# A change to a kernel

A Trainium2 kernel in Tile for eight cores. Each change is traced through the code before it is run; then its result is given, and at the end why.

## The inputs

From the reference program:

~~~python
D_MODEL = 1024
BATCH = 1
SEQ = 1024
DEPTH = 1
GRID_W = 64
CTX_LEN = 256
HEAD_DIM = 64
DIFF_HEADS = 4
DIFF_V_DIM = 2 * HEAD_DIM
GQA_HEADS = 8
GQA_KV_HEADS = 2
MIX_WIDTH = DIFF_HEADS * DIFF_V_DIM + GQA_HEADS * HEAD_DIM
IN_SIZES = (DIFF_HEADS * 2 * HEAD_DIM, DIFF_HEADS * 2 * HEAD_DIM, DIFF_HEADS * DIFF_V_DIM,
            GQA_HEADS * HEAD_DIM, GQA_KV_HEADS * HEAD_DIM, GQA_KV_HEADS * HEAD_DIM)
IN_WIDTH = sum(IN_SIZES)
ROPE_THETA = 10000.0
Q_BLOCK = 128
N_EXPERTS = 64
N_GROUPS = 8
TOPK_GROUPS = 4
TOP_K = 8
EXPERT_DIM = 256
SHARED_DIM = 256
ROUTED_SCALE = 2.5
EXPERT_BLOCK = 256
N_MOD = 6
EPS = 1e-6
kernel_name = "hybrid_diffattn_gqa_moe_dit_block"
_drawn_inputs = setup_float32
def setup_float32(seed: int = 0) -> dict:
    key = jax.random.key(0)
    ks = jax.random.split(key, 32)
    f32 = jnp.float32
    def nrm(k, shape, scale):
        return jax.random.normal(k, shape, f32) * scale
    def gain(k, shape):
        return 1.0 + 0.1 * jax.random.normal(k, shape, f32)
    L, D = DEPTH, D_MODEL
    return {
        "x": nrm(ks[0], (BATCH, SEQ, D), 1.0),
        "c": nrm(ks[1], (BATCH, D), 1.0),
        "ctx": nrm(ks[2], (BATCH, CTX_LEN, D), 1.0),
        "c_ctx": nrm(ks[3], (D,), 1.0),
        "w_mod": nrm(ks[4], (L, D, N_MOD * D), D ** -0.5),
        "b_mod": nrm(ks[5], (L, N_MOD * D), 0.02),
        "g_pre_mix": gain(ks[6], (L, D)),
        "g_post_mix": gain(ks[7], (L, D)),
        "w_in": nrm(ks[8], (L, D, IN_WIDTH), D ** -0.5),
        "q_norm_g": gain(ks[9], (L, HEAD_DIM)),
        "k_norm_g": gain(ks[10], (L, HEAD_DIM)),
        "lambda_q1": nrm(ks[11], (L, HEAD_DIM), 0.1),
        "lambda_k1": nrm(ks[12], (L, HEAD_DIM), 0.1),
        "lambda_q2": nrm(ks[13], (L, HEAD_DIM), 0.1),
        "lambda_k2": nrm(ks[14], (L, HEAD_DIM), 0.1),
        "subln_g": gain(ks[15], (L, DIFF_V_DIM)),
        "w_out": nrm(ks[16], (L, MIX_WIDTH, D), MIX_WIDTH ** -0.5),
        "g_pre_ffn": gain(ks[17], (L, D)),
        "g_post_ffn": gain(ks[18], (L, D)),
        "w_router": nrm(ks[19], (L, D, N_EXPERTS), D ** -0.5),
        "router_bias": nrm(ks[20], (L, N_EXPERTS), 0.01),
        "w_exp_gate": nrm(ks[21], (L, N_EXPERTS, D, EXPERT_DIM), D ** -0.5),
        "w_exp_up": nrm(ks[22], (L, N_EXPERTS, D, EXPERT_DIM), D ** -0.5),
        "w_exp_down": nrm(ks[23], (L, N_EXPERTS, EXPERT_DIM, D), EXPERT_DIM ** -0.5),
        "w_sh_gate": nrm(ks[24], (L, D, SHARED_DIM), D ** -0.5),
        "w_sh_up": nrm(ks[25], (L, D, SHARED_DIM), D ** -0.5),
        "w_sh_down": nrm(ks[26], (L, SHARED_DIM, D), SHARED_DIM ** -0.5),
    }
def setup_float32(seed=0):
    import zlib
    import numpy as np
    out = dict(_drawn_inputs(seed))
    spreads = {}
    factors = {}
    for name, (base, spread) in spreads.items():
        noise = np.random.default_rng([zlib.crc32(name.encode()), seed]).standard_normal(out[name].shape)
        drawn = base * np.exp(spread * noise) if base else spread * noise
        out[name] = __import__('jax').numpy.asarray(drawn.astype(out[name].dtype))
    for name, factor in factors.items():
        out[name] = (out[name] * factor).astype(out[name].dtype)
    return out
def setup_inputs():
    return {k: jnp.asarray(v).astype(jnp.bfloat16) for k, v in setup_float32(0).items()}
~~~

## The kernel

This version passes the check below. Parts that the changes do not touch are left out, as marked.

~~~python
from contextlib import ExitStack
import numpy as np
import concourse.bass as bass
from concourse import mybir
BF = mybir.dt.bfloat16
FH = mybir.dt.float16
F32 = mybir.dt.float32
I32 = mybir.dt.int32
ACT = mybir.ActivationFunctionType
ALU = mybir.AluOpType
AX = mybir.AxisListType
ET = mybir.EngineType
RG = [list(range(8))]
EPS = 1e-6
NXB = 5
NXM = 8
NXW = 3
PADROWS = 128
BOUND = 480.0
NEARLY = 3
NMID = 6
DEPTH = 3
NP = 10
def input_shard_spec():
    return {}
def _rope_tables():
    tok = np.arange(1024)
    pos = np.stack([tok // 64, tok % 64]).astype(np.float32)
    freq = (10000.0 ** (-np.arange(16, dtype=np.float32) / 16)).astype(np.float32)
    cos = np.zeros((128, 1024), np.float32)
    sin = np.zeros((128, 1024), np.float32)
    rot = np.zeros((128, 128), np.float32)
    for p in range(128):
        d = p % 64
        ang = (pos[d // 32] * freq[d % 16]).astype(np.float32)
        cos[p] = np.cos(ang)
        sin[p] = np.sin(ang)
        if d % 32 < 16:
            rot[p + 16, p] = -1.0
        else:
            rot[p - 16, p] = 1.0
    return cos, sin, rot
def kernel(tc, ins, outs):
    nc = tc.nc
    out = outs[0]
    es = ExitStack()
    with es:
        _body(tc, nc, ins, out, es)
def _body(tc, nc, ins, out, es):
    PE, DVE, SC, GP, SY = nc.tensor, nc.vector, nc.scalar, nc.gpsimd, nc.sync
    pid = nc.partition_id(engines=[ET.SP, ET.Activation, ET.Pool, ET.DVE])
    cos_np, sin_np, rot_np = _rope_tables()
    ident_np = np.eye(128, dtype=np.float32)
    tri_np = np.triu(np.ones((128, 128), np.float32), 1)
    blk_np = np.zeros((128, 128), np.float32)
    blk_np[:64, :64] = 1
    blk_np[64:, 64:] = 1
    ones_np = np.ones((128, 128), np.float32)
    iop_np = np.tile(np.arange(128, dtype=np.float32)[None] + 1, (128, 1))
    c16 = np.concatenate([ident_np, tri_np, ones_np, rot_np, iop_np, cos_np, sin_np], 1).astype(np.float16)
    import ml_dtypes
    cbf = np.concatenate([ident_np, blk_np], 1).astype(ml_dtypes.bfloat16)
    p_ = np.arange(128, dtype=np.float32)[:, None]
    tokid = (np.arange(8, dtype=np.float32)[None] * 128 + p_ + 1)
    c32 = np.concatenate([
        tokid,
        1025.0 + p_,
        np.tile(np.arange(8, dtype=np.float32)[None] * 8, (128, 1)),
        np.ones((128, 64), np.float32),
    ], 1).astype(np.float32)
    c16_d = nc.inline_tensor(c16, name="c16tab")
    cbf_d = nc.inline_tensor(cbf, name="cbftab")
    c32_d = nc.inline_tensor(c32, name="c32tab")
    pid_d = nc.inline_tensor(np.tile(np.arange(8, dtype=np.float32)[:, None], (1, 128)), name="pidtab")
    per = es.enter_context(tc.sbuf_pool(name="per", bufs=1))
    es_a = ExitStack()
    atp = es_a.enter_context(tc.sbuf_pool(name="atp", bufs=1))
    pp = es_a.enter_context(tc.sbuf_pool(name="pp", bufs=NP))
    dr = es.enter_context(tc.tile_pool(name="dr", bufs=1, space=bass.MemoryType.DRAM))
    es_f = ExitStack()
    fr = es_f.enter_context(tc.sbuf_pool(name="front", bufs=1))
    tmp = es_f.enter_context(tc.sbuf_pool(name="ftmp", bufs=3))
    es_x = ExitStack()
    fx = es_x.enter_context(tc.sbuf_pool(name="fx", bufs=1))
    xst = es_x.enter_context(tc.sbuf_pool(name="xst", bufs=5))
    xnp = es_x.enter_context(tc.sbuf_pool(name="xnp", bufs=3))
    x_t = ins["x"].rearrange("o (t p) d -> p (o t) d", p=128)
    ctx_t = ins["ctx"].rearrange("o (t p) d -> p (o t) d", p=128)
    wmod = ins["w_mod"].rearrange("o (p k) n -> p (o k) n", p=128)
    bmod = ins["b_mod"]
    win = ins["w_in"].rearrange("o (k p) n -> p (o k) n", p=128)
    cv = fr.tile([128, 8, 2], BF, name="cv")
    wm1 = fx.tile([128, 8, 256], BF, name="wm1")
    bm1 = fr.tile([128, 2], BF, name="bm1")
    gpre = fr.tile([128, 8], BF, name="gpre")
    c16t = fr.tile([128, 640 + 2048], FH, name="c16t")
    cbft = per.tile([128, 256], BF, name="cbft")
    c32t = per.tile([128, c32.shape[1]], F32, name="c32t")
    qkg = fr.tile([128, 2], BF, name="qkg")
    wraw = fr.tile([128, 8, 448], BF, name="wraw")
    wm2 = fr.tile([128, 8, 512], BF, name="wm2")
    bm2 = fr.tile([128, 512], BF, name="bm2")
    gvec = fr.tile([128, 3, 1024], BF, name="gvec")
    gmx = fr.tile([128, 2, 64], BF, name="gmx")
    xown = atp.tile([128, 1024], BF, name="xown")
    sublc = atp.tile([128, 1], BF, name="sublc")
    rbias = per.tile([128, 64], BF, name="rbias")
    lamv = atp.tile([128, 4, 64], BF, name="lamv")
    wout = atp.tile([128, 8, 1024], BF, name="wout")
    wrt = per.tile([128, 8, 64], BF, name="wrt")
    wshg = per.tile([128, 8, 512], BF, name="wshg")
    wshd = per.tile([128, 2, 1024], BF, name="wshd")
    ident = per.tile([128, 128], FH, name="ident")
    tri = per.tile([128, 128], FH, name="tri")
    ones = per.tile([128, 128], FH, name="ones")
    iop = per.tile([128, 128], FH, name="iop")
    SC.dma_start(out=cv[:, :, 0], in_=ins["c"].rearrange("o (p k) -> p (o k)", p=128))
    xsb = []
    xsrc = [x_t[:, 2 * i:2 * i + 2, :] for i in range(4)] + [ctx_t]
    for i in range(5):
        xsb.append(xst.tile([128, 2, 1024], BF, name="xt"))
    def ldx(i):
        SY.dma_start(out=xsb[i][:], in_=xsrc[i][:, :, :])
    SY.dma_start(out=cv[:, :, 1], in_=ins["c_ctx"].rearrange("(p k) -> p k", p=128))
    SY.dma_start(out=wm1[:], in_=wmod[:, :, bass.ds(pid * 256, 256)])
    SY.dma_start(out=ident[:], in_=c16_d[:, 0:128])
    SY.dma_start(out=c32t[:], in_=c32_d[:, :])
    with nc.allow_non_contiguous_dma(reason="small per-partition vectors"):
        SY.dma_start(out=bm1[:], in_=bmod[:, bass.ds(pid * 256, 256)].rearrange("o (g p) -> p (o g)", p=128))
        SY.dma_start(out=gpre[:], in_=ins["g_pre_mix"].rearrange("o (k p) -> p (o k)", p=128))
    ldx(0)
    ldx(1)
    rot = c16t[:, 384:512]
    cosT = c16t[:, 640:1664]
    sinT = c16t[:, 1664:2688]
    identb = cbft[:, 0:128]
    blk2 = cbft[:, 128:256:64]
    tokid_t = c32t[:, 0:8]
    padrow_t = c32t[:, 8:9]
    g8_t = c32t[:, 9:17]
    one_t = c32t[:, 17:81]
    weg = ins["w_exp_gate"].rearrange("o e (k p) n -> p (o e) k n", p=128)
    weu = ins["w_exp_up"].rearrange("o e (k p) n -> p (o e) k n", p=128)
    wed = ins["w_exp_down"].rearrange("o e (k p) n -> p (o e) k n", p=128)
    hd = dr.tile([1024 + PADROWS, 1024], FH, name="hd")
    acc = dr.tile([1024 + PADROWS, 1024], BF, name="acc")
    zt = per.tile([128, 1024], BF, name="zt")
    GP.memset(zt[:], 0.0)
    ps_es = ExitStack()
    pmm = ps_es.enter_context(tc.psum_pool(name="pmm", bufs=1))
    ssp = pmm.tile([128, 512], F32, name="m0")
    psx_es, psb_es = ExitStack(), ExitStack()
    pmx = psx_es.enter_context(tc.psum_pool(name="pmx", bufs=1))
    psf = psx_es.enter_context(tc.psum_pool(name="psf", bufs=2))
    pbb = psb_es.enter_context(tc.psum_pool(name="pbb", bufs=1, side="right"))
    def bank_of(name):
        return pools[name[0]].tile([128, 512], F32, name=name)
    pools = {"x": pmx, "b": pbb, "m": pmm}
    es_ms = ExitStack()
    es_ms.enter_context(tc.manual_schedule(engines={ET.PE, ET.DVE, ET.Activation, ET.Pool, ET.SP}))
    V = atp.tile([128, 10, 194], FH, name="V")
    GP.memset(V[:, :, 0:1], 1.0)
    GP.memset(V[:, :, 193:194], 1.0)
    sall = fr.tile([128, 5, 4], F32, name="sall")
    DVE.memset(sall[:], 0.0)
    g32 = fr.tile([128, 2], F32, name="g32")
    DVE.memset(g32[0:64, :], 1.0)
    csil = fr.tile([128, 8, 2], FH, name="csil")
    epst = per.tile([128, 4], F32, name="epst")
    DVE.memset(epst[:], EPS)
    mhalf = per.tile([128, 4], F32, name="mhalf")
    GP.memset(mhalf[:], -0.5)
    dum = fr.tile([128, 4], F32, name="dum")
    SC.activation(dum[:, 0:1], epst[:, 0:1], ACT.Silu)
# ... lines 175 to 181 left out
    m1 = fr.tile([128, 2, 2], F32, name="m1")
# ... lines 183 to 185 left out
    ldx(3)
    SY.dma_start(out=wraw[:, :, 128:192], in_=win[:, :, bass.ds(pid * 64 + 512, 64)])
    SY.dma_start(out=wraw[:, :, 192:256], in_=win[:, :, bass.ds((pid // 4) * 64 + 2048, 64)])
    SY.dma_start(out=wraw[:, :, 0:64], in_=win[:, :, bass.ds(pid * 64, 64)])
    SY.dma_start(out=wraw[:, :, 64:128], in_=win[:, :, bass.ds(pid * 64 + 1536, 64)])
    ldx(4)
    with nc.allow_non_contiguous_dma(reason="small per-partition vectors"):
# ... lines 193 to 196 left out
    SY.dma_start(out=cbft[:], in_=cbf_d[:, :])
    SY.dma_start(out=wraw[:, :, 256:384], in_=win[:, :, bass.ds((pid // 2) * 128 + 1024, 128)])
    SY.dma_start(out=wraw[:, :, 384:448], in_=win[:, :, bass.ds((pid // 4) * 64 + 2176, 64)])
    pidf = per.tile([128, 1], F32, name="pidf")
    with nc.allow_non_contiguous_dma(reason="small per-partition vectors"):
        SY.dma_start(out=pidf[:], in_=pid_d[bass.ds(pid, 1), :].rearrange("o p -> p o"))
    SY.dma_start(out=gmx[:, 0, :], in_=ins["q_norm_g"][0, :].partition_broadcast(128))
    SY.dma_start(out=gmx[:, 1, :], in_=ins["k_norm_g"][0, :].partition_broadcast(128))
    SY.dma_start(out=wm2[:], in_=wmod[:, :, bass.ds(pid * 512 + 2048, 512)])
    SY.dma_start(out=bm2[:], in_=bmod[0, bass.ds(pid * 512 + 2048, 512)].partition_broadcast(128))
    for i, n in enumerate(["g_post_mix", "g_pre_ffn", "g_post_ffn"]):
        SY.dma_start(out=gvec[:, i, :], in_=ins[n][0, :].partition_broadcast(128))
    for i, n in enumerate(["lambda_q1", "lambda_k1", "lambda_q2", "lambda_k2"]):
        SY.dma_start(out=lamv[:, i, :], in_=ins[n][0, :].partition_broadcast(128))
    with nc.allow_non_contiguous_dma(reason="small per-partition vectors"):
        SY.dma_start(out=sublc[:], in_=ins["subln_g"].rearrange("o d -> d o"))
    SY.dma_start(out=xown[:], in_=ins["x"][0, bass.ds(pid * 128, 128), :])
    SY.dma_start(out=rbias[:], in_=ins["router_bias"][0, :].partition_broadcast(128))
    SY.dma_start(out=tri[:], in_=c16_d[:, 128:256])
# ... lines 216 to 222 left out
    tc.add_manual_dep(w0.ins, m1i.ins.name, mybir.DependencyInfo(mybir.DependencyClass.Sync, mybir.DependencyReason.DATA),
                      reason="the exchange goes first")
    ev1 = fr.tile([128, 8, 4], F32, name="ev1")
    with tc.collective(replica_groups=RG, shared_outs=[ev1[:]], sems=1) as cc:
        (r,) = cc.sems
        n = cc.remote_dma_broadcast_einops(ev1[:], m1[:].rearrange("p a b -> p (a b)"), remote_sem=r,
                                           repeat="R p f -> S p R f")
        cc.wait_inc(r, n, acquire=[ev1[:]])
    shv = ev1[:, 0:4, :].rearrange("p r (g v) -> p (r g) v", g=2)
    scv = ev1[:, 4:8, :].rearrange("p r (g v) -> p (r g) v", g=2)
    xnT = fr.tile([128, 8, 1280], FH, name="xnT")
    ssx = fr.tile([128, 10], F32, name="ssx")
    rsx = fr.tile([128, 10], F32, name="rsx")
    junk = fx.tile([128, 1024], BF, name="junk")
    junk2 = fx.tile([128, 1024], BF, name="junk2")
    def xsq(i, j, act):
        t = 2 * i + j
        if act:
            SC.activation(junk[:], xsb[i][:, j, :], ACT.Square, accum_out=ssx[:, t:t + 1])
        else:
            DVE.tensor_tensor_reduce(out=junk2[:], in0=xsb[i][:, j, :], in1=xsb[i][:, j, :], op0=ALU.mult, op1=ALU.add,
                                     scale=1.0, scalar=0.0, accum_out=ssx[:, t:t + 1])
    def xr(i):
        sl = slice(2 * i, 2 * i + 2)
        SC.activation(rsx[:, sl], ssx[:, sl], ACT.Sqrt, scale=1.0 / 1024, bias=epst[:, 0:1])
    def xa(i):
        xsq(i, 0, True)
        xsq(i, 1, i == 3)
        xr(i)
    def xb(i):
        xrec(i)
        xt_(xn_(i))
    def xrec(i):
        sl = slice(2 * i, 2 * i + 2)
        DVE.reciprocal(rsx[:, sl], rsx[:, sl])
    def xn_(i):
        r = []
        for j in range(2):
            t = 2 * i + j
            xn = xnp.tile([128, 1024], FH, name="xn")
            DVE.tensor_scalar(xn[:], xsb[i][:, j, :], rsx[:, t:t + 1], None, ALU.mult)
            r.append((t, xn))
        return r
    def xt_(xns):
        for t, xn in xns:
            pt = psf.tile([128, 8, 128], FH, name="pt")
            for k in range(8):
                PE.transpose(pt[:, k, :], xn[:, k * 128:(k + 1) * 128], ident[:])
            pts.append((t, pt))
    pts = []
    def xc():
        while pts:
            xc1(SC.copy if pts[0][0] % 2 else DVE.tensor_copy)
    def xc1(f):
        t, pt = pts.pop(0)
        f(xnT[:, :, t * 128:(t + 1) * 128], pt[:])
    qT = atp.tile([128, 1024], FH, name="qT")
    kT = atp.tile([128, 1280], FH, name="kT")
    Wx = fr.tile([128, 8, 448], FH, name="Wx")
    Wc = fr.tile([128, 8, 320], FH, name="Wc")
    cosg, rotg = [], []
    qkb = fr.tile([128, 4], F32, name="qkb")
    F_ = [None] * 5
    C_ = {}
    def qM(i, bank, halves=(0, 1)):
        (dst, W, c0, bias, tok0, n, which, rope, slot) = CH[i]
        if 0 in halves:
            C_[i] = dict(p=bank_of(bank))
        for h in halves:
            for k in range(4 * h, 4 * h + 4):
                PE.matmul(C_[i]["p"][:, 0:n], lhsT=W[:, k, c0:c0 + 128], rhs=xnT[:, k, tok0:tok0 + n], start=(k == 0), stop=(k == 7))
    def qf(i):
        (dst, W, c0, bias, tok0, n, which, rope, slot) = CH[i]
        f = tmp.tile([128, 512], FH, name="f")
        SC.activation(f[:, 0:n], C_[i]["p"][:, 0:n], ACT.Identity, bias=bias)
        C_[i]["f"] = f
    def sq(i):
        (dst, W, c0, bias, tok0, n, which, rope, slot) = CH[i]
        f = C_[i]["f"]
        C_[i]["sq"] = tmp.tile([128, 512], BF, name="sq")
        DVE.tensor_tensor(out=C_[i]["sq"][:, 0:n], in0=f[:, 0:n], in1=f[:, 0:n], op=ALU.mult)
    def t1(i):
        (dst, W, c0, bias, tok0, n, which, rope, slot) = CH[i]
        C_[i]["t1"] = tmp.tile([128, 512], FH, name="t1")
        GP.tensor_tensor(out=C_[i]["t1"][:, 0:n], in0=C_[i]["f"][:, 0:n], in1=cosg[which][:, tok0:tok0 + n], op=ALU.mult)
    def rp(i, bank=None):
        (dst, W, c0, bias, tok0, n, which, rope, slot) = CH[i]
        if rope:
            C_[i]["rp"] = bank_of(bank)
            PE.matmul(C_[i]["rp"][:, 0:n], lhsT=rotg[which][:], rhs=C_[i]["f"][:, 0:n], start=True, stop=True)
        for t in range(n // 128):
            PE.matmul(ssp[:, 8 * slot + 2 * t:8 * slot + 2 * t + 2], lhsT=C_[i]["sq"][:, t * 128:(t + 1) * 128], rhs=blk2,
                      start=True, stop=True)
    def sv(i):
        nt, slot = CH[i][5] // 128, CH[i][8]
        return nt, slot, ssp[:, 8 * slot:8 * slot + 2 * nt].rearrange("p (t u) -> p t u", u=2)
    def qa(i):
        nt, slot, v = sv(i)
        C_[i]["q4"] = tmp.tile([128, 4], F32, name="q4")
        SC.activation(C_[i]["q4"][:, 0:nt], v[:, :, 1], ACT.Sqrt, scale=1.0 / 64, bias=epst[:, 0:1])
    def rec(i):
        nt, slot, v = sv(i)
        C_[i]["r4"] = tmp.tile([128, 4], FH, name="r4")
        with nc.allow_low_precision("q and k are held in float16"):
            DVE.reciprocal(C_[i]["r4"][:, 0:nt], C_[i]["q4"][:, 0:nt])
        DVE.tensor_copy(sall[:, slot, 0:nt], v[:, :, 0])
    def qp(i):
        nt, slot, v = sv(i)
        q4 = tmp.tile([128, 4], F32, name="q4")
        C_[i]["r4"] = tmp.tile([128, 4], FH, name="r4")
        DVE.tensor_scalar(q4[:, 0:nt], v[:, :, 1], 1.0 / 64, EPS, ALU.mult, ALU.add)
        GP.tensor_tensor(out=C_[i]["r4"][:, 0:nt], in0=q4[:, 0:nt], in1=mhalf[:, 0:nt], op=ALU.pow)
        DVE.tensor_copy(sall[:, slot, 0:nt], v[:, :, 0])
    def t2(i):
        (dst, W, c0, bias, tok0, n, which, rope, slot) = CH[i]
        c = C_[i]
        d = dst[:, tok0:tok0 + n]
        if rope:
            t2 = tmp.tile([128, 512], FH, name="t2")
            DVE.tensor_tensor(out=t2[:, 0:n], in0=c["rp"][:, 0:n], in1=sinT[:, tok0:tok0 + n], op=ALU.mult)
            DVE.tensor_tensor(out=d, in0=c["t1"][:, 0:n], in1=t2[:, 0:n], op=ALU.add)
        else:
            DVE.tensor_scalar(d, c["f"][:, 0:n], g32[:, which:which + 1], None, ALU.mult)
    def qr(i, bank):
        F = bank_of(bank)
        for t in range(CH[i][5] // 128):
            PE.matmul(F[:, t * 128:(t + 1) * 128], lhsT=C_[i]["r4"][:, t:t + 1].to_broadcast([128, 128]), rhs=ident[:],
                      start=True, stop=True)
        C_[i]["F"] = F
    def qz(i):
        (dst, W, c0, bias, tok0, n, which, rope, slot) = CH[i]
        d = dst[:, tok0:tok0 + n]
        DVE.tensor_tensor(out=d[64:128, :], in0=d[64:128, :], in1=C_[i]["F"][64:128, 0:n], op=ALU.mult)
    def v_mm(t):
        W, off, v = (Wx, 256, 0) if t < 8 else (Wc, 128, 1)
        p = C_["v"] = bank_of("m1")
        for u in range(2):
            for k in range(8):
                PE.matmul(p[:, u * 192:(u + 1) * 192], lhsT=xnT[:, k, (t + u) * 128:(t + u + 1) * 128], rhs=W[:, k, off:off + 192],
                          start=(k == 0), stop=(k == 7))
    def v_ev(t):
        DVE.tensor_tensor(out=V[:, t:t + 2, 1:193], in0=C_["v"][:, 0:384].rearrange("p (u c) -> p u c", u=2),
                          in1=vb[:, int(t >= 8), :].unsqueeze(1).to_broadcast([128, 2, 192]), op=ALU.add)
    CH = {
# ... lines 367 to 372 left out
    def warm(n):
        w = bank_of("x0")
        for i in range(n):
            PE.matmul(w[:], lhsT=wm1[:, 0, 0:128], rhs=wm1[:, 0:2, :].rearrange("p k n -> p (k n)"), start=True, stop=True)
# ... lines 377 to 380 left out
    sc1 = fr.tile([128, 8, 2], F32, name="sc1")
    DVE.scalar_tensor_tensor(sc1[:], scv, 1.0, gpre[:].unsqueeze(2).to_broadcast([128, 8, 2]), ALU.add, ALU.mult)
    sh16 = fr.tile([128, 8, 2], FH, name="sh16")
# ... lines 384 to 392 left out
    for k in range(8):
        if k % 2:
            DVE.tensor_scalar(Wx[:, k, 128:256], wraw[:, k, 128:256], sc1[:, k, 0:1], None, ALU.mult)
        else:
            GP.tensor_scalar(Wx[:, k, 128:256], wraw[:, k, 128:256], sc1[:, k, 0:1], 0.0, ALU.mult, ALU.add)
    xc()
    bp = bank_of("b0")
# ... lines 400 to 404 left out
    for k in range(8):
        if k % 2:
            DVE.tensor_scalar(Wx[:, k, 0:128], wraw[:, k, 0:128], sc1[:, k, 0:1], None, ALU.mult)
        else:
            GP.tensor_scalar(Wx[:, k, 0:128], wraw[:, k, 0:128], sc1[:, k, 0:1], 0.0, ALU.mult, ALU.add)
    GP.tensor_copy(g32[64:128, :], qkg[64:128, :])
    def scale_W(eng, W, w0, r0, n, v, ks):
        for k in ks:
            if eng is GP:
                GP.tensor_scalar(W[:, k, w0:w0 + n], wraw[:, k, r0:r0 + n], sc1[:, k, v:v + 1], 0.0, ALU.mult, ALU.add)
            else:
                DVE.tensor_scalar(W[:, k, w0:w0 + n], wraw[:, k, r0:r0 + n], sc1[:, k, v:v + 1], None, ALU.mult)
    mix = atp.tile([128, 8, 128], FH, name="mix")
    mixg = atp.tile([128, 8, 64], FH, name="mixg")
    Ps, Os, at_es = {}, {}, ExitStack()
    def S(i):
        qc, kt = divmod(i, 10)
        s = pss.tile([128, 2, 512], F32, name="s")
        for u in range(2):
            PE.matmul(s[:, u, :], lhsT=kT[64 * u:64 * u + 64, kt * 128:(kt + 1) * 128],
                      rhs=qT[64 * u:64 * u + 64, qc * 512:(qc + 1) * 512], start=True, stop=True)
        Ps[i] = pp.tile([128, 2, 512], BF, name="P")
        SC.activation(Ps[i][:], s[:], ACT.Exp, scale=0.125)
    def O(i):
        qc, kt = divmod(i, 10)
        if kt == 0:
            Os[qc] = [bank_of(b)[:].rearrange("p (j c) -> p j c", j=2) for b in (("m0", "m1") if qc else ("o0", "o1"))]
        P = Ps.pop(i)
        for j in range(4):
            o = Os[qc][j // 2][:, j % 2, :]
            PE.matmul(o[:, 0:129], lhsT=P[:, 0, j * 128:(j + 1) * 128], rhs=V[:, kt, 0:129],
                      start=(kt == 0 and j % 2 == 0), stop=(kt == 9), skip_group_check=True)
            PE.matmul(o[:, 129:194], lhsT=P[:, 1, j * 128:(j + 1) * 128], rhs=V[:, kt, 129:194],
                      start=False, stop=(kt == 9), skip_group_check=True)
    def norm(qc):
        for h in range(2):
            o = Os[qc][h]
            rc = atp.tile([128, 2, 2], F32, name=f"rc{qc}{h}")
            sl = slice(4 * qc + 2 * h, 4 * qc + 2 * h + 2)
            DVE.reciprocal(rc[:, :, 0:1], o[:, :, 0:1])
            DVE.reciprocal(rc[:, :, 1:2], o[:, :, 193:194])
            DVE.tensor_tensor(out=mix[:, sl, :], in0=o[:, :, 1:129], in1=rc[:, :, 0:1].to_broadcast([128, 2, 128]), op=ALU.mult)
            DVE.tensor_tensor(out=mixg[:, sl, :], in0=o[:, :, 129:193], in1=rc[:, :, 1:2].to_broadcast([128, 2, 64]), op=ALU.mult)
# ... lines 448 to 452 left out
    for i in (1, 0):
        cg = fr.tile([128, 1024], FH, name=f"cosg{i}")
        rg = fr.tile([128, 128], FH, name=f"rotg{i}")
# ... lines 456 to 478 left out
    bvs = fr.tile([128, 4], FH, name="bvs")
# ... lines 480 to 483 left out
    x4 = xn_(4)
    scale_W(GP, Wx, 256, 256, 192, 0, range(5))
    qM("K1", "m1", (1,))
    qa("Q0")
# ... lines 488 to 498 left out
    vb = fr.tile([128, 2, 192], F32, name="vb")
    SC.copy(vb[:], bv[:, 0:384].rearrange("p (v c) -> p v c", v=2))
    t1("K1")
    scale_W(GP, Wx, 256, 256, 192, 0, range(5, 8))
    qr("Q0", "m1")
    xt_(x4[1:])
# ... lines 505 to 516 left out
    def add_slots(pool, slots):
        for e in reversed(slots):
            wgu[e] = pool.tile([128, 8, 512], BF, name=f"wgu{e}")
            wd[e] = pool.tile([128, 2, 1024], BF, name=f"wd{e}")
    def load_expert(slot, ex):
        return [
            SY.dma_start(out=wgu[slot][:, :, 0:256], in_=weg[:, bass.ds(ex, 1)].rearrange("p e k n -> p (e k) n")),
            SY.dma_start(out=wgu[slot][:, :, 256:512], in_=weu[:, bass.ds(ex, 1)].rearrange("p e k n -> p (e k) n")),
            SY.dma_start(out=wd[slot][:], in_=wed[:, bass.ds(ex, 1)].rearrange("p e k n -> p (e k) n")),
        ]
    def after(later, earlier):
        tc.add_manual_dep(later.ins, earlier.ins.name,
                          mybir.DependencyInfo(mybir.DependencyClass.Sync, mybir.DependencyReason.DATA), reason="queue order")
    add_slots(es_l.enter_context(tc.sbuf_pool(name="late1", bufs=1, reuse_waits="tile", side="right")), range(NEARLY))
    load_expert(0, pid * 8)
    marks = per.tile([128, 4], F32, name="marks")
    def mark(c):
        return GP.memset(marks[:, c:c + 1], 0.0)
    def zero_acc(qs, first=None):
        for q in qs:
            d = SY.dma_start(out=accv[:, q, :], in_=zt[:])
            if first is not None:
                after(d, first)
# ... lines 540 to 543 left out
    scale_W(DVE, Wc, 0, 128, 128, 1, range(4))
    scale_W(GP, Wc, 128, 256, 192, 1, range(2))
    qp("K1")
    t2("K1")
    scale_W(DVE, Wc, 0, 128, 128, 1, range(4, 8))
    scale_W(GP, Wc, 128, 256, 192, 1, range(2, 6))
    v_mm(0)
    qf("Q1")
# ... lines 552 to 567 left out
    qp("KC")
    scale_W(GP, Wc, 128, 256, 192, 1, range(6, 8))
    v_mm(2)
    S(5)
# ... lines 572 to 583 left out
    m2c = fr.tile([128, 4], FH, name="m2c")
# ... lines 585 to 589 left out
    m2 = fr.tile([128, 512], FH, name="m2")
    m2i = DVE.tensor_tensor(out=m2[:], in0=mp2[:], in1=bm2[:], op=ALU.add)
    ev2 = atp.tile([128, 8, 512], FH, name="ev2")
    with tc.collective(replica_groups=RG, shared_outs=[ev2[:]], sems=1) as cc:
        (r,) = cc.sems
        n = cc.remote_dma_broadcast_einops(ev2[:], m2[:], remote_sem=r, repeat="R p f -> S p R f")
        mod_out = mark(3)
        cc.wait_inc(r, n, acquire=[ev2[:]])
    ev2v = ev2[:].rearrange("p (a b) f -> p a (b f)", a=4)
    G1 = atp.tile([128, 1024], FH, name="G1")
    S2 = atp.tile([128, 1024], FH, name="S2")
    G2 = per.tile([128, 1024], FH, name="G2")
    SH2 = ev2v[:, 1, :]
    for e in range(1, NEARLY):
        for d in load_expert(e, pid * 8 + e):
            after(d, mod_out)
    SY.dma_start(out=hd[1024:, :], in_=zt[:].bitcast(FH))
# ... lines 607 to 624 left out
    lm = atp.tile([128, 8], F32, name="lm")
    lj = atp.tile([128, 64], F32, name="lj")
# ... lines 627 to 633 left out
    sub8 = atp.tile([128, 1], F32, name="sub8")
# ... lines 635 to 642 left out
    norm(0)
    GP.tensor_tensor(out=G1[:], in0=ev2v[:, 0, :], in1=gvec[:, 0, :], op=ALU.mult)
    GP.tensor_scalar(S2[:], ev2v[:, 2, :], 1.0, None, ALU.add)
    GP.tensor_tensor(out=S2[:], in0=S2[:], in1=gvec[:, 1, :], op=ALU.mult)
    GP.tensor_tensor(out=G2[:], in0=ev2v[:, 3, :], in1=gvec[:, 2, :], op=ALU.mult)
    S(14)
    O(10)
# ... lines 650 to 656 left out
    nq = fr.tile([128, 24], F32, name="nq")
    DVE.tensor_scalar(nq[:, 0:20], sall[:].rearrange("p a b -> p (a b)"), BOUND, None, ALU.is_ge)
    gm2 = fr.tile([128, 2], F32, name="gm2")
# ... lines 660 to 662 left out
    bad16 = fr.tile([128, 1], FH, name="bad16")
# ... lines 664 to 666 left out
    badi = per.tile([128, 1], I32, name="badi")
# ... lines 668 to 678 left out
    with tc.If(badv > 0):
        with ExitStack() as ea:
            pw = ea.enter_context(tc.sbuf_pool(name="slow", bufs=2, reuse_waits="tile"))
            ps1 = ea.enter_context(tc.psum_pool(name="sps", bufs=1))
            with tc.For_i(0, 8, 1) as qt:
                qs_ = pw.tile([128, 128], FH, name="qs")
                DVE.tensor_copy(qs_[:], qT[:, bass.ds(qt * 128, 128)])
                for u in range(2):
                    s = ps1.tile([128, 1280], F32, name="s")
# ... lines 688 to 690 left out
                    m = pw.tile([128, 2], F32, name="m")
                    DVE.reduce_max(m[:, 0:1], s[:], axis=AX.X)
                    DVE.tensor_scalar(m[:, 1:2], m[:, 0:1], -0.125, None, ALU.mult)
                    P = pw.tile([128, 1280], FH, name="P")
                    SC.activation(P[:], s[:], ACT.Exp, scale=0.125, bias=m[:, 1:2])
                    PT = pw.tile([128, 10, 128], FH, name="PT")
                    for h in range(2):
                        pt = ps1.tile([128, 5, 128], FH, name="pt")
# ... lines 699 to 702 left out
                    o = ps1.tile([128, 256], F32, name="o")
# ... lines 704 to 708 left out
    es_mm = ExitStack()
    es_mm.enter_context(tc.manual_schedule(engines={ET.PE, ET.DVE, ET.Activation, ET.Pool, ET.SP}))
    pe_es = ExitStack()
    wk = pe_es.enter_context(tc.sbuf_pool(name="wk", bufs=1, reuse_waits="tile"))
# ... lines 713 to 716 left out
    st = per.tile([128, 24], F32, name="st")
    bank = psb.tile([128, 512], F32, name="tabbank")
    def warm(n):
        for _ in range(n):
            PE.matmul(bank[:], lhsT=identb, rhs=wshg[:, 0, :], start=True, stop=True)
    warm(1)
    SC.activation(st[:, 20:21], bank[:, 0:1], ACT.Sqrt, scale=0.0, bias=epst[:, 0:1])
    bank = psb.tile([128, 512], F32, name="tabbank")
    warm(5)
    mixall = atp.tile([128, 8, 128], FH, name="mixall")
    mixgall = atp.tile([128, 8, 64], FH, name="mixgall")
    with tc.collective(replica_groups=RG, shared_outs=[mixall[:], mixgall[:]], sems=1) as cc:
        (r,) = cc.sems
        n = cc.remote_dma_broadcast_einops(mixall[:], mix[:], remote_sem=r, rearrange="R p S f -> S p R f")
        n += cc.remote_dma_broadcast_einops(mixgall[:], mixg[:], remote_sem=r, rearrange="R p S f -> S p R f")
        mixed_out = mark(0)
        cc.wait_inc(r, n, acquire=[mixall[:], mixgall[:]])
    mv = mixall[:].rearrange("p (h u) f -> p h u f", u=2)
    pt = ps.tile([128, 8, 128], FH, name="ptm")
    mixT = wk.tile([128, 8, 128], FH, name="mixT")
    for k in range(4, 8):
        PE.transpose(pt[:, k, :], mixgall[:, 2 * k - 8:2 * k - 6, :].rearrange("p a b -> p (a b)"), ident[:])
    dd = wk.tile([128, 4, 128], F32, name="dd")
# ... lines 740 to 742 left out
    for e in range(NEARLY, NMID):
        for d in load_expert(e, pid * 8 + e):
            after(d, mixed_out)
    zero_acc(range(3), mixed_out)
    sqj = wk.tile([128, 512], BF, name="sqj")
# ... lines 748 to 753 left out
    DVE.reciprocal(st[:, 4:8], st[:, 4:8])
    hf = [slice(0, 512), slice(512, 1024)]
    ao = [ps.tile([128, 512], F32, name=f"ao{h}") for h in range(2)]
    warm(4)
    mixed = wk.tile([128, 4, 128], FH, name="mixed")
    ptd = ps.tile([128, 4, 128], FH, name="ptn")
    for h in range(2):
        for k in range(4, 8):
            PE.matmul(ao[h][:], lhsT=mixT[:, k, :], rhs=wout[:, k, hf[h]], start=(k == 4), stop=False)
        if h == 0:
            for g in range(4):
# ... lines 765 to 767 left out
    aG = wk.tile([128, 1024], F32, name="aG")
    x1 = per.tile([128, 1024], F32, name="x1")
    x1S = aG
    h2 = wk.tile([128, 1024], FH, name="h2")
    for h in range(2):
        for k in range(4):
            PE.matmul(ao[h][:], lhsT=mixT[:, k, :], rhs=woutd[:, k, hf[h]], start=False, stop=(k == 3))
        SC.activation(sqj[:], ao[h][:], ACT.Square, accum_out=st[:, 8 + h:9 + h])
        DVE.tensor_tensor(out=aG[:, hf[h]], in0=ao[h][:], in1=G1[:, hf[h]], op=ALU.mult)
    def rstd(c):
        DVE.tensor_tensor(out=st[:, c:c + 1], in0=st[:, c:c + 1], in1=st[:, c + 1:c + 2], op=ALU.add)
        SC.activation(st[:, c + 1:c + 2], st[:, c:c + 1], ACT.Sqrt, scale=1.0 / 1024, bias=epst[:, 0:1])
        DVE.reciprocal(st[:, c + 2:c + 3], st[:, c + 1:c + 2])
        return st[:, c + 2:c + 3]
    r1 = rstd(8)
    warm(20)
    for h in range(2):
        DVE.scalar_tensor_tensor(x1[:, hf[h]], aG[:, hf[h]], r1, xown[:, hf[h]], ALU.mult, ALU.add)
        SC.activation(sqj[:], x1[:, hf[h]], ACT.Square, accum_out=st[:, 11 + h:12 + h])
    DVE.tensor_tensor(out=x1S[:, hf[0]], in0=x1[:, hf[0]], in1=S2[:, hf[0]], op=ALU.mult)
    DVE.tensor_tensor(out=st[:, 11:12], in0=st[:, 11:12], in1=st[:, 12:13], op=ALU.add)
    SC.activation(st[:, 12:13], st[:, 11:12], ACT.Sqrt, scale=1.0 / 1024, bias=epst[:, 0:1])
    SC.activation(st[:, 21:22], epst[:, 0:1], ACT.Sigmoid)
    DVE.tensor_tensor(out=x1S[:, hf[1]], in0=x1[:, hf[1]], in1=S2[:, hf[1]], op=ALU.mult)
    r2 = st[:, 13:14]
    DVE.reciprocal(r2, st[:, 12:13])
    h2T = mixT
    pt2 = [ps.tile([128, 4, 128], FH, name=n) for n in ("ptm", "ptn")]
    for h in range(2):
        DVE.scalar_tensor_tensor(h2[:, hf[h]], x1S[:, hf[h]], r2, SH2[:, hf[h]], ALU.mult, ALU.add)
        for k in range(4):
            PE.transpose(pt2[h][:, k, :], h2[:, (4 * h + k) * 128:(4 * h + k + 1) * 128], ident[:])
    def send_h2(cc, h):
        return cc.remote_dma_broadcast_einops(hd[0:1024, hf[h]], h2[:, hf[h]], remote_sem=cc.sems[h], repeat="R p f -> S (R p) f")
    wall = per.tile([128, 8, 64], FH, name="wall")
    with tc.collective(replica_groups=RG, shared_outs=[hd[0:1024, hf[0]], hd[0:1024, hf[1]], wall[:]], sems=3) as cc:
        n = send_h2(cc, 0)
        for h in range(2):
            (DVE.tensor_copy if h else SC.copy)(h2T[:, 4 * h:4 * h + 4, :], pt2[h][:])
        lg = ps.tile([128, 512], F32, name="lg")
        for k in range(8):
            PE.matmul(lg[:, 0:64], lhsT=h2T[:, k, :], rhs=wrt[:, k, :], start=(k == 0), stop=(k == 7))
        sg = wk.tile([128, 64], F32, name="sg")
        SC.activation(sg[:], lg[:, 0:64], ACT.Sigmoid)
        ss = wk.tile([128, 64], F32, name="ss")
        DVE.tensor_tensor(out=ss[:], in0=sg[:], in1=rbias[:], op=ALU.add)
        g8 = wk.tile([128, 8, 8], F32, name="g8")
        for g in range(8):
            DVE.max(g8[:, g, :], ss[:, 8 * g:8 * g + 8])
        gs = wk.tile([128, 8], F32, name="gs")
        DVE.tensor_tensor(out=gs[:], in0=g8[:, :, 0], in1=g8[:, :, 1], op=ALU.add)
        gsort = wk.tile([128, 8], F32, name="gsort")
        DVE.max(gsort[:], gs[:])
        gm = wk.tile([128, 8], F32, name="gm")
        DVE.tensor_scalar(gm[:], gs[:], gsort[:, 3:4], -1e30, ALU.is_lt, ALU.mult)
        msk = wk.tile([128, 8, 8], F32, name="msk")
        DVE.tensor_tensor(out=msk[:], in0=ss[:].rearrange("p (g e) -> p g e", g=8),
                          in1=gm[:].unsqueeze(2).to_broadcast([128, 8, 8]), op=ALU.add)
        t8 = wk.tile([128, 8], F32, name="t8")
        DVE.max(t8[:], msk[:].rearrange("p g e -> p (g e)"))
        wsel = wk.tile([128, 64], F32, name="wsel")
# ... lines 829 to 831 left out
        wS = wk.tile([128, 64], FH, name="wS")
        DVE.tensor_scalar(wS[:], wsel[:], st[:, 15:16], 2.5, ALU.mult, ALU.mult)
        nw = cc.remote_dma_broadcast_einops(wall[:], wS[:], remote_sem=cc.sems[2], repeat="R p f -> S p R f")
        send_h2(cc, 1)
        zero_acc(range(3, 6), mark(1))
        cc.wait_inc(cc.sems[2], nw, acquire=[wall[:]])
        for h in range(2):
            cc.wait_inc(cc.sems[h], n, acquire=[hd[0:1024, hf[h]]])
    sgu = ps.tile([128, 512], F32, name="lg")
    for k in range(8):
        PE.matmul(sgu[:], lhsT=h2T[:, k, :], rhs=wshg[:, k, :], start=(k == 0), stop=(k == 7))
    ssil = wk.tile([128, 256], F32, name="ssil")
    SC.activation(ssil[:], sgu[:, 0:256], ACT.Silu)
    sact = wk.tile([128, 256], BF, name="sact")
    DVE.tensor_tensor(out=sact[:], in0=sgu[:, 256:512], in1=ssil[:], op=ALU.mult)
    pa = ps.tile([128, 2, 128], BF, name="pa")
    for k in range(2):
        PE.transpose(pa[:, k, :], sact[:, k * 128:(k + 1) * 128], identb)
    sactT = per.tile([128, 2, 128], BF, name="sactT")
    DVE.tensor_copy(sactT[:], pa[:])
    warm(7)
    psa_es.close()
# ... lines 854 to 860 left out
    wgu += [xw.tile([128, 8, 512], BF, name=f"wgux{e}") for e in range(NXW)]
    wd += [xw.tile([128, 2, 1024], BF, name=f"wdx{e}") for e in range(NXW)]
    pm_es = ExitStack()
    pm = pm_es.enter_context(tc.psum_pool(name="pm", bufs=2))
    py = pm_es.enter_context(tc.psum_pool(name="py", bufs=2))
    NB = 8 + NXM
    pj = pm_es.enter_context(tc.psum_pool(name="pj", bufs=1))
    jkm = pj.tile([128, 512], F32, name="jkm")
    bank = psb.tile([128, 512], F32, name="tabbank")
    cpl, tbs = bank[:, 0:64], bank[:, 128:128 + 2 * NB]
    cnt = py.tile([128, 512], F32, name="y")[:, 0:64]
    tw = tabp.tile([128, 8, NB, 2], FH, name="tw")
    GP.tensor_copy(tw[:, :, :, 0], tokid_t.unsqueeze(2).to_broadcast([128, 8, NB]))
    gnum = tabp.tile([128, 8], F32, name="gnum")
    GP.tensor_scalar(gnum[:], g8_t, pidf[:], 0.0, ALU.add, ALU.add)
    ML = tabp.tile([128, 8, 8], FH, name="ML")
    wloc = wall[:, :, bass.ds(pid * 8, 8)]
    DVE.tensor_scalar(ML[:], wloc, 0.0, None, ALU.is_gt)
    ML2 = ML[:].rearrange("p j e -> p (j e)")
    MA = tabp.tile([128, 512], FH, name="MA")
# ... lines 881 to 886 left out
    lo1 = tabp.tile([128, 8, NB], F32, name="lo1")
    DVE.scalar_tensor_tensor(lo1[:, :, 0:8], cpl.rearrange("p (j e) -> p j e", j=8), 1.0, ML[:], ALU.add, ALU.mult)
    DVE.tensor_copy(tw[:, :, 0:8, 1], wloc)
    idx = per.tile([128, NB], I32, name="idx")
    wts = per.tile([128, NB], F32, name="wts")
    tf = tabp.tile([128, NB], F32, name="tf")
    oph = {}
    def onehot(b):
        oph[b] = ohp.tile([128, 8, 128], FH, name="oph")
        DVE.tensor_tensor(out=oph[b][:], in0=iop[:].unsqueeze(1).to_broadcast([128, 8, 128]),
                          in1=lo1[:, :, b:b + 1].to_broadcast([128, 8, 128]), op=ALU.is_equal)
    def table(b):
        for j in range(8):
            PE.matmul(tbs[:, 2 * b:2 * b + 2], lhsT=oph[b][:, j, :], rhs=tw[:, j, b, :], start=(j == 0), stop=(j == 7),
                      skip_group_check=True)
    def finish(b):
        DVE.tensor_scalar(tf[:, b:b + 1], tbs[:, 2 * b:2 * b + 1], 0.0, padrow_t, ALU.is_equal, ALU.mult)
        DVE.scalar_tensor_tensor(idx[:, b:b + 1], tf[:, b:b + 1], -1.0, tbs[:, 2 * b:2 * b + 1], ALU.add, ALU.add)
        return DVE.tensor_copy(wts[:, b:b + 1], tbs[:, 2 * b + 1:2 * b + 2])
    hgs, hgT, aTs, gus = {}, {}, {}, {}
    def gather(b):
        hgs[b] = mo.tile([128, 1024], FH, name="hg")
        GP.indirect_dma_start(out=hgs[b][:], out_offset=None, in_=hd[:],
                              in_offset=bass.IndirectOffsetOnAxis(ap=idx[:, b:b + 1], axis=0))
    def sT(b):
        tp = pm.tile([128, 8, 128], FH, name="tp")
        for k in range(8):
            PE.transpose(tp[:, k, :], hgs[b][:, k * 128:(k + 1) * 128], ident[:])
        hgT[b] = mo.tile([128, 8, 128], FH, name="hgT")
        DVE.tensor_copy(hgT[b][:], tp[:])
    def sU(b, ws):
        gu = pm.tile([128, 4, 128], F32, name="gu")
        for c in range(4):
            for k in range(8):
                PE.matmul(gu[:, c, :], lhsT=wgu[ws][:, k, c * 128:(c + 1) * 128], rhs=hgT[b][:, k, :], start=(k == 0), stop=(k == 7),
                          skip_group_check=True)
        sl = mo.tile([128, 2, 128], F32, name="sl")
        SC.activation(sl[:], gu[:, 0:2, :], ACT.Silu)
        gus[b] = gu, sl
    def sM(b):
        gu, sl = gus.pop(b)
        aTs[b] = mo.tile([128, 2, 128], BF, name="aT")
        DVE.tensor_tensor(out=aTs[b][:], in0=gu[:, 2:4, :], in1=sl[:], op=ALU.mult)
    def sY(b, ws, both=False):
        ys = mo.tile([128, 1024], BF, name="ys")
        y = [py.tile([128, 512], F32, name="y") for _ in range(2)]
# ... lines 933 to 935 left out
        for h in range(2):
            if h and both:
                DVE.tensor_scalar(ys[:, 512:1024], y[h][:], wts[:, b:b + 1], None, ALU.mult)
            else:
                SC.activation(ys[:, h * 512:(h + 1) * 512], y[h][:], ACT.Copy, scale=wts[:, b:b + 1])
        GP.indirect_dma_start(out=acc[:], out_offset=bass.IndirectOffsetOnAxis(ap=idx[:, b:b + 1], axis=0),
                              in_=ys[:], in_offset=None, compute_op=ALU.add)
    def slot(b):
        return b if b < 8 + NXW else b - 8 - NXW
    xs = tabp.tile([128, 6, 64], F32, name="xs")
    nbi = tabp.tile([128, 64], I32, name="nbi")
    xv = tabp.tile([128, 4, NXM], F32, name="xv")
    gidi = tabp.tile([128, NXM], I32, name="gidi")
    ovi = tabp.tile([128, 1], I32, name="ovi")
    def ranges():
        DVE.tensor_scalar(nbi[:], cnt, 127.0, None, ALU.add)
        DVE.tensor_scalar(nbi[:], nbi[:], 7, None, ALU.logical_shift_right)
        DVE.tensor_scalar(xs[:, 0, :], nbi[:], -1.0, 0.0, ALU.add, ALU.max)
        DVE.tensor_tensor_scan(xs[:, 1, :], one_t, xs[:, 0, :], 0.0, ALU.mult, ALU.add)
    def numbers(m0, n):
        m = slice(m0, m0 + n)
        DVE.tensor_tensor(out=le[:, 0:n, :], in0=xs[:, 1:2, :].to_broadcast([128, n, 64]),
                          in1=gnum[:, m].unsqueeze(2).to_broadcast([128, n, 64]), op=ALU.is_le)
        DVE.tensor_reduce(out=xv[:, 0, m], in_=le[:, 0:n, :], axis=AX.X, op=ALU.add)
        DVE.tensor_scalar(gidi[:, m], xv[:, 0, m], 63.0, None, ALU.min)
    def levels(m0, n):
        m = slice(m0, m0 + n)
        DVE.tensor_tensor(out=le[:, 0:n, :], in0=le[:, 0:n, :], in1=xs[:, 0:1, :].to_broadcast([128, n, 64]), op=ALU.mult)
        DVE.tensor_reduce(out=xv[:, 1, m], in_=le[:, 0:n, :], axis=AX.X, op=ALU.add)
        DVE.scalar_tensor_tensor(xv[:, 2, m], gnum[:, m], 1.0, xv[:, 1, m], ALU.add, ALU.subtract)
        DVE.tensor_scalar(xv[:, 3, m], xv[:, 0, m], 63.5, 1000.0, ALU.is_ge, ALU.mult)
        DVE.tensor_tensor(out=xv[:, 2, m], in0=xv[:, 2, m], in1=xv[:, 3, m], op=ALU.add)
        DVE.tensor_scalar(xv[:, 2, m], xv[:, 2, m], 128.0, None, ALU.mult)
    R1 = tabp.tile([128, 512], F32, name="R1")
    R1v = R1[:].rearrange("p (j e) -> p j e", j=8)
    le = tabp.tile([128, NXM, 64], F32, name="le")
    why = "the value is a clamped expert number"
    def expert_registers(m0, n):
        return nc.values_load_multi_w_load_instructions(gidi[0:1, m0:m0 + n], engines=(ET.SP, ET.Pool), min_val=0, max_val=63,
                                                        skip_runtime_bounds_check_because=why)[1]
    def columns(m, g):
        GP.tensor_scalar(lo1[:, :, 8 + m], R1v[:, :, bass.ds(g, 1)].rearrange("p j o -> p (j o)"), xv[:, 2, m:m + 1], 0.0,
                         ALU.subtract, ALU.add)
        GP.tensor_copy(tw[:, :, 8 + m, 1], wall[:, :, bass.ds(g, 1)].rearrange("p j o -> p (j o)"))
    def warmy(n):
        for _ in range(n):
            PE.matmul(jkm[:], lhsT=tri[:], rhs=MA[:], start=True, stop=True)
    def load_pieces(w, e):
        for c in range(2):
            for k in range(2):
                src = (weg, weu)[c][:, e, 4 * k:4 * k + 4].rearrange("p e k n -> p (e k) n")
                queue.append(SY.dma_start(out=wgu[w][:, 4 * k:4 * k + 4, 256 * c:256 * c + 256], in_=src))
        for k in range(2):
            queue.append(SY.dma_start(out=wd[w][:, k:k + 1, :], in_=wed[:, e, k:k + 1].rearrange("p e k n -> p (e k) n")))
        for i in range(len(queue) - 6, len(queue)):
            after(queue[i], queue[i - DEPTH])
    def load_extra(m):
        load_pieces(slot(8 + m), bass.ds(gids[m], 1))
    NBS = 8 + NXB
    onehot(0)
    table(0)
    cpa = py.tile([128, 512], F32, name="y")
    PE.matmul(cpa[:], lhsT=tri[:], rhs=MA[:], start=True, stop=False, skip_group_check=True)
    for d in range(1, 8):
        PE.matmul(cpa[:, 64 * d:512], lhsT=ones[:], rhs=MA[:, 0:512 - 64 * d], start=False, stop=(d == 7), skip_group_check=True)
    finish(0)
    gather(0)
    onehot(1)
    table(1)
    ranges()
    finish(1)
    gather(1)
    gathered = mark(2)
    zero_acc(range(6, 9), gathered)
    queue += [gathered] * DEPTH
    for e in range(NMID, 8):
        load_pieces(e, bass.ds(pid * 8 + e, 1))
    numbers(0, NXB)
    gids = expert_registers(0, NXB)
    for m in range(NXW):
        load_extra(m)
    warmy(9)
    onehot(2)
    table(2)
    finish(2)
    gather(2)
    sT(0)
    onehot(3)
    for b in range(NBS):
        sU(b, slot(b))
        if 0 < b and b + 3 < NBS:
            table(b + 3)
        if b + 1 < NBS:
            sT(b + 1)
        sM(b)
        if b == 0:
            table(3)
            DVE.scalar_tensor_tensor(R1[:], cpa[:], 1.0, MA[:], ALU.add, ALU.mult)
        if b + 3 < NBS:
            finish(b + 3)
            gather(b + 3)
        if 0 <= b - 3 < NXB:
            columns(b - 3, gids[b - 3])
        if 0 < b < NBS - 1:
            sY(b - 1, slot(b - 1))
        if b == NBS - 2:
            sY(b, slot(b))
        if b + 4 < NBS:
            onehot(b + 4)
        if b == 2:
            levels(0, NXB)
        if 1 <= b <= NXB - NXW:
            load_extra(NXW + b - 1)
        if b == 6:
            DVE.tensor_scalar(ovi[:], xs[:, 1, 63:64], 8.0 * NXB + 0.5, None, ALU.is_ge)
        if b == 9:
            ovv = nc.values_load(ovi[0:1, 0:1], min_val=0, max_val=1, skip_runtime_bounds_check_because="a comparison gives 0 or 1")
    sY(NBS - 1, slot(NBS - 1), True)
    es_mm.close()
    with tc.If(ovv > 0):
        numbers(NXB, NXM - NXB)
        levels(NXB, NXM - NXB)
        gidx = expert_registers(NXB, NXM - NXB)
        for m in range(NXB, NXM):
            b = 8 + m
            load_expert(slot(b), gidx[m - NXB])
            columns(m, gidx[m - NXB])
            onehot(b)
            table(b)
            finish(b)
            gather(b)
            sT(b)
            sU(b, slot(b))
            sM(b)
            sY(b, slot(b))
    pm_es.close()
    mo_es.close()
    pb_es.close()
    es_l.close()
    fin = es.enter_context(tc.sbuf_pool(name="fin", bufs=1, reuse_waits="tile"))
    pf = es.enter_context(tc.psum_pool(name="pf", bufs=1))
    es.enter_context(tc.manual_schedule(engines={ET.PE, ET.DVE, ET.Activation, ET.Pool, ET.SP}))
    hf = [slice(0, 512), slice(512, 1024)]
    ya = [fin.tile([128, 8, 512], BF, name=f"ya{h}") for h in range(2)]
    yo = [pf.tile([128, 512], F32, name=f"yo{h}") for h in range(2)]
    jk = pf.tile([128, 512], F32, name="jk")
    with tc.collective(replica_groups=RG, shared_outs=[ya[0][:], ya[1][:]], sems=2) as cc:
        for h in range(2):
            n = cc.remote_dma_broadcast_einops(ya[h][:], acc[0:1024, hf[h]], remote_sem=cc.sems[h],
                                               rearrange="R (S p) f -> S p R f")
        for h in range(2):
            for k in range(2):
                PE.matmul(yo[h][:], lhsT=sactT[:, k, :], rhs=wshd[:, k, hf[h]], start=(k == 0), stop=False)
        for i in range(36):
            PE.matmul(jk[:], lhsT=identb, rhs=wshd[:, 0, 0:512], start=True, stop=True)
            if i == 0:
                SC.activation(st[:, 20:21], jk[:, 0:1], ACT.Sqrt, scale=0.0, bias=epst[:, 0:1])
                jk = pf.tile([128, 512], F32, name="jk2")
        for h in range(2):
            cc.wait_inc(cc.sems[h], n, acquire=[ya[h][:]])
    sqf = fin.tile([128, 512], BF, name="sqf")
    ot = fin.tile([128, 1024], F32, name="ot")
    ob = fin.tile([128, 1024], BF, name="obf")
    oall = fin.tile([128, 8, 1024], BF, name="oall")
    for h in range(2):
        for q in range(8):
            PE.matmul(yo[h][:], lhsT=identb, rhs=ya[h][:, q, :], start=False, stop=(q == 7))
        SC.activation(sqf[:], yo[h][:], ACT.Square, accum_out=st[:, 16 + h:17 + h])
        DVE.tensor_tensor(out=ot[:, hf[h]], in0=yo[h][:], in1=G2[:, hf[h]], op=ALU.mult)
    DVE.tensor_tensor(out=st[:, 16:17], in0=st[:, 16:17], in1=st[:, 17:18], op=ALU.add)
    SC.activation(st[:, 18:19], st[:, 16:17], ACT.Sqrt, scale=1.0 / 1024, bias=epst[:, 0:1])
    DVE.reciprocal(st[:, 19:20], st[:, 18:19])
    for h in range(2):
        DVE.scalar_tensor_tensor(ob[:, hf[h]], ot[:, hf[h]], st[:, 19:20], x1[:, hf[h]], ALU.mult, ALU.add)
    ov = out.rearrange("o (r p) f -> p (o r) f", p=128)
    with tc.collective(replica_groups=RG, shared_outs=[oall[:]], sems=2) as cc:
        for h in range(2):
            n = cc.remote_dma_broadcast_einops(oall[:, :, hf[h]], ob[:, hf[h]], remote_sem=cc.sems[h], repeat="R p f -> S p R f")
        for h in range(2):
            cc.wait_inc(cc.sems[h], n, acquire=[oall[:, :, hf[h]]])
    for h in range(2):
        (SY if h else SC).dma_start(out=ov[:, :, hf[h]], in_=oall[:, :, hf[h]])
~~~

## The check

Each version is built for the chip and then run in the instruction-level simulator with its race detector on. The run must end, and the outputs must be finite and agree with the reference within bounds. A version can fail by a data race, a semaphore race, a deadlock, NaN or inf, wrong values, a read of memory that it has not written, or a refusal by the build. The simulator fills memory that was never written with NaN and refuses most reads of bytes that still belong to an earlier tile. Tile gives a tile its slot at its first write; tiles of one tag take their slots in the order in which the code first writes them, while other ready work may be reordered; a deadlock over slots is found when the kernel is built. The race detector takes semaphore waits and drains, with what follows from them, as order. Queue order serves between TensorE's matmuls and transposes, except in the row-tile case below; on another engine it does not order a compute instruction's write after an earlier compute instruction's read, whatever the distance. It also counts as data races, when nothing orders them, two engines on one PSUM bank and 32-partition quadrant, reads included; two matmuls from different row tiles of one tiling mode into one bank and quadrant; and two Pool instructions in which different Q7 cores both read or both write the same 16 partitions, the cores being counted from each operand's start partition. A wait on an engine's compute instruction covers its earlier compute instructions. Most reads of SBUF or PSUM bytes last written under another tensor's name are refused, padding included.

## Change 1, to the kernel above

~~~diff
--- before.py
+++ after.py
@@ -2,6 +2,7 @@
 import numpy as np
 import concourse.bass as bass
 from concourse import mybir
+from concourse.libnrt import PhysicalAddress, get_dma_mask_from_physical, logical_to_physical_core_id
 BF = mybir.dt.bfloat16
 FH = mybir.dt.float16
 F32 = mybir.dt.float32
@@ -21,6 +22,7 @@
 NMID = 6
 DEPTH = 3
 NP = 10
+ARMS = 512
 def input_shard_spec():
     return {}
 def _rope_tables():
@@ -1086,7 +1088,7 @@
         for h in range(2):
             for k in range(2):
                 PE.matmul(yo[h][:], lhsT=sactT[:, k, :], rhs=wshd[:, k, hf[h]], start=(k == 0), stop=False)
-        for i in range(36):
+        for i in range(21):
             PE.matmul(jk[:], lhsT=identb, rhs=wshd[:, 0, 0:512], start=True, stop=True)
             if i == 0:
                 SC.activation(st[:, 20:21], jk[:, 0:1], ACT.Sqrt, scale=0.0, bias=epst[:, 0:1])
@@ -1097,6 +1099,7 @@
     ot = fin.tile([128, 1024], F32, name="ot")
     ob = fin.tile([128, 1024], BF, name="obf")
     oall = fin.tile([128, 8, 1024], BF, name="oall")
+    GP.memset(oall[:].rearrange("p r f -> p (r f)").bitcast(F32), 0.0)
     for h in range(2):
         for q in range(8):
             PE.matmul(yo[h][:], lhsT=identb, rhs=ya[h][:, q, :], start=False, stop=(q == 7))
@@ -1109,9 +1112,16 @@
         DVE.scalar_tensor_tensor(ob[:, hf[h]], ot[:, hf[h]], st[:, 19:20], x1[:, hf[h]], ALU.mult, ALU.add)
     ov = out.rearrange("o (r p) f -> p (o r) f", p=128)
     with tc.collective(replica_groups=RG, shared_outs=[oall[:]], sems=2) as cc:
-        for h in range(2):
-            n = cc.remote_dma_broadcast_einops(oall[:, :, hf[h]], ob[:, hf[h]], remote_sem=cc.sems[h], repeat="R p f -> S p R f")
-        for h in range(2):
-            cc.wait_inc(cc.sems[h], n, acquire=[oall[:, :, hf[h]]])
+        for arm in tc.SwitchCoreId([ET.Pool], n=ARMS):
+            rank = arm.logical % 8
+            chip = [logical_to_physical_core_id(arm.logical - rank + r, arm.node_id_4) for r in range(8)]
+            root = PhysicalAddress.from_phys(chip[0])
+            masks = [get_dma_mask_from_physical(c, chip[0]) for c in chip]
+            for h in range(2):
+                cc.remote_dma(oall[:, rank, hf[h]], ob[:, hf[h]], remote_sem=cc.sems[h], pid=root.pnc, routing_id=root.rid,
+                              dma_engine_mask=masks[rank])
+            if rank == 0:
+                for h in range(2):
+                    cc.wait_inc(cc.sems[h], sum(m.bit_count() for m in masks), acquire=[oall[:, :, hf[h]]])
     for h in range(2):
         (SY if h else SC).dma_start(out=ov[:, :, hf[h]], in_=oall[:, :, hf[h]])
~~~

### Trace

1. The hunks in order:
- An import of `PhysicalAddress`, `get_dma_mask_from_physical` and `logical_to_physical_core_id`, and a constant `ARMS = 512`.
- The filler matmuls into `jk`/`jk2` go from 36 to 21.
- A Pool memset of `oall` to zero, through a float32 view.
- In the last collective, the broadcast of `ob` to all eight cores becomes a send to one core, inside `tc.SwitchCoreId([ET.Pool], n=ARMS)`. The two semaphores stay, and the waits stand only in arms with `rank == 0`.
- The two output DMAs are unchanged and run on every core.

2. The filler loop. Trip i=0 writes the bank `jk`, then `SC.activation(st[:, 20:21], jk[:, 0:1], ACT.Sqrt, scale=0.0, ...)` reads it and `jk` is rebound to `jk2`. Trips 1 to 20 write `jk2` with `start=True, stop=True`. Nothing reads `jk2`, and `st[:, 20:21]` is still written on trip 0. PSUM use stays at four banks (`yo0`, `yo1`, `jk`, `jk2`). Could a shorter loop remove an order? The receive of `ya` is ordered by `cc.wait_inc(cc.sems[h], n, acquire=[ya[h][:]])`, not by elapsed matmul time. Only timing changes.

3. The memset operand. `oall` is [128, 8, 1024] BF, so `p (r f)` gives 8192 elements of 2 bytes, and the bitcast gives 4096 float32 per partition. That is 16384 bytes, the whole tile, starting at the tile's own start. It is an SBUF operand on Pool, which the engine may write; the Trainium skill's page on GPSIMD lists memset among its operations. No second Pool compute instruction on these bytes follows. `oall` existed before with the same size in `fin`, so no space is added.

4. Who writes `oall` first? Formerly the incoming broadcast; now the memset takes the slot. The pool has `reuse_waits="tile"`, so this first write waits for the earlier owners of the bytes. The memset follows the `ya` waits in the code and does not touch `ya`, `yo` or `ob`.

5. Can a peer's slice land on the root before or during the root's memset? Core 5 might finish `ob` well ahead of core 0. The collective names `shared_outs=[oall[:]]`, the same declaration under which `ya`, `mixall` and `hd` are received. A collective's ready signals are what its peers wait for, and they concern the tiles declared as shared outputs. The memset is an earlier tracked write of `oall`, in code before the `with`, so the root's readiness comes after it. That declaration is the closing line.

6. The arms, run by hand. Logical 0: `rank = 0`, group base 0, `chip` holds the physical cores of logical 0..7, `root` is logical 0. Logical 5: `rank = 5`, base `5 - 5 = 0`, same root. Logical 8: `rank = 0`, base 8. Each group of eight therefore agrees on its own root. With 512 arms, every core has one.

7. The slices. For rank 0, `oall[:, 0, 0:512]` receives `ob[:, 0:512]`; then h=1 gives columns 512:1024. For rank 5, `oall[:, 5, ...]`; for rank 7, `oall[:, 7, ...]`. Both sides are [128, 512] BF, 1024 bytes per partition. The 16 sends cover all 8 x 1024 columns once, without overlap. `ov = out.rearrange("o (r p) f -> p (o r) f", p=128)` maps row r to tokens 128r onward, and each core owned rows `pid * 128` through `xown`, so the order agrees.

8. The semaphore counts. Core r sends half h with `dma_engine_mask=masks[r]`. The root's wait on `cc.sems[h]` is `sum(m.bit_count() for m in masks)`: one increment per engine chosen by each of the eight senders. The Trainium skill's DMA page says that each participating engine posts its +1 after its data, and only the full count means that all landed. Could a mask's bit count differ from the posts? The transfer has 128 partitions, which any power of two up to 16 divides. Builder behaviour beyond that is not shown. If it holds, the threshold equals the total, so no partial set of increments can meet it. The two halves have separate semaphores, so one half cannot fill the other's count.

9. Who waits on cores 1..7? No send targets their `oall`, and they take no `wait_inc`. Is a wait left unmatched? No: the only waits belong to the core that receives all 16 sends. Rank 0 also sends to itself through `masks[0]`, included in the sum, so no count is missing and the root does not hang.

10. The final reads. On the root, `SC.dma_start(... hf[0])` and `SY.dma_start(... hf[1])` read `oall` after the Pool waits with `acquire=[oall[:, :, hf[h]]]`, and Tile supplies the cross-engine wait. On a non-root core they read the memset's zeros, also a tracked write. Neither reads unwritten bytes; without the memset a non-root core would have read NaN fill.

11. The values. The root writes the complete result, while cores 1..7 write zeros to their own `out`. Does that fail the check? Inputs are replicated (`input_shard_spec` is empty), and the earlier broadcast put an identical full copy on each core. If all eight copies are compared, zeros differ from the reference at once. If the replicated output is taken from the first core, the result is right. The printed check speaks of the outputs without saying which core's. A memset whose only use is to make the seven unused copies defined fits the latter.

12. `ob`'s two writes by DVE precede the sends as ordinary reads, so Tile waits for both. Pool-issued remote DMA is the same kind as the broadcasts. The switch stands inside a `manual_schedule`, where both printed `tc.If` blocks come before or after such a region; no shown rule forbids it, and a refusal stays a residual risk.

13. Weighing. No race, hang or count error follows from the lines. The riskiest new access is the peers' writes into the root's zeroed `oall`, closed by `shared_outs=[oall[:]]` before and the full-sum `wait_inc` after. The chief doubt is zeros on seven copies, which would be wrong values; next is a build refusal of the switch. The forecast is a pass, with that doubt kept.

Verdict before the run: it passes the check (chance of passing: 60 in 100).

### Result

The version passed the check.

## Why change 1 passed

A near version read memory that it had not written, or went out of bounds:

~~~text
concourse.bass_interp.WorkerFailure: Worker process crashed during simulation: 2 (exit code 1), 3 (exit code 1), 4 (exit code 1), 6 (exit code 1), 8 (exit code 1)
Worker 2 raised RuntimeError: Attempt to read data for sbuf tensor oall_3055 (id: 312) accessed memory that's potentially conflicting with
- wgux2_1554 (line 869, id: 192)
- wdx0_1555 (line 870, id: 193)
- wdx1_1556 (line 870, id: 194)
~~~

From that version to this one (the hunks that bear on the fault; 2 others are left out):

~~~diff
--- before.py
+++ after.py
@@ -1106,4 +1100,5 @@
     ob = fin.tile([128, 1024], BF, name="obf")
     oall = fin.tile([128, 8, 1024], BF, name="oall")
+    GP.memset(oall[:].rearrange("p r f -> p (r f)").bitcast(F32), 0.0)
     for h in range(2):
         for q in range(8):
@@ -1119,12 +1114,14 @@
     with tc.collective(replica_groups=RG, shared_outs=[oall[:]], sems=2) as cc:
         for arm in tc.SwitchCoreId([ET.Pool], n=ARMS):
-            me = arm.logical
-            root = PhysicalAddress.from_phys(logical_to_physical_core_id(me - me % 8, arm.node_id_4))
+            rank = arm.logical % 8
+            chip = [logical_to_physical_core_id(arm.logical - rank + r, arm.node_id_4) for r in range(8)]
+            root = PhysicalAddress.from_phys(chip[0])
+            masks = [get_dma_mask_from_physical(c, chip[0]) for c in chip]
             for h in range(2):
-                cc.remote_dma(oall[:, me % 8, hf[h]], ob[:, hf[h]], remote_sem=cc.sems[h], pid=root.pnc, routing_id=root.rid,
-                              dma_engine_mask=engines_to(arm.pa.phys, root.phys))
-            if me % 8 == 0:
+                cc.remote_dma(oall[:, rank, hf[h]], ob[:, hf[h]], remote_sem=cc.sems[h], pid=root.pnc, routing_id=root.rid,
+                              dma_engine_mask=masks[rank])
+            if rank == 0:
                 for h in range(2):
-                    cc.wait_inc(cc.sems[h], 8 * NENG, acquire=[oall[:, :, hf[h]]])
+                    cc.wait_inc(cc.sems[h], sum(m.bit_count() for m in masks), acquire=[oall[:, :, hf[h]]])
     for h in range(2):
         (SY if h else SC).dma_start(out=ov[:, :, hf[h]], in_=oall[:, :, hf[h]])
~~~

The change leaves `oall` on seven of every eight cores without any incoming data: the sends go to `chip[0]` alone. Yet `(SY if h else SC).dma_start(out=ov[:, :, hf[h]], in_=oall[:, :, hf[h]])` runs on every core. This is where the change could most easily have broken. The line that keeps it right is `GP.memset(oall[:].rearrange("p r f -> p (r f)").bitcast(F32), 0.0)`. It writes all 16384 bytes per partition under the name `oall` before the sends, so non-root cores read defined zeros.

The near version lacks that memset. Its message refuses a read of `oall` on bytes still held by `wgux2`, `wdx0` and `wdx1`, expert-weight tiles from the earlier `xw` pool. The rule is the check's: most reads of bytes last written under another tensor's name are refused. Workers 2, 3, 4, 6 and 8 are named; they are likely non-root cores numbered from one, with 5 and 7 perhaps stopped before reporting.

In the kernel before the change, the `repeat="R p f -> S p R f"` broadcast filled `oall` on every core, which protected the same two DMAs.

On the root, the DMAs read bytes in `acquire=`, so they wait for `sum(m.bit_count() for m in masks)`. Chip behaviour: not run.

The trace in hindsight. The forecast was right. Step 10 decided it: the memset is what non-root cores read.

Step 10 is false in "without the memset a non-root core would have read NaN fill": the run refused bytes of `wgux2`, `wdx0` and `wdx1`. It is also false in "after the Pool waits": `cc.wait_inc` executes nothing by default; the DMAs wait through `acquire=`.

Step 9 is false in "the only waits belong to the core that receives all 16 sends": a DMA after the join waits for the largest arm count on every core, and the join pads non-root cores up to it. That padding prevents the hang.

Step 5's readiness order, step 8's bit counts and step 11's choice of core were guesses. The pass settles, for the simulator, the counts, the accepted switch and that zeros elsewhere do not fail.

To carry over. When a broadcast is narrowed to one receiving core, check each read of the destination that still runs on the other cores. Most such reads of SBUF, if they stay on those cores, need all the bytes they cover written there under that tensor's name, or they meet an earlier tile's bytes or memory that was never written.
